# A change to a kernel

A Trainium2 kernel in raw Bass. Each change is traced through the code before it is run; then its result is given, and at the end why.

## The inputs

From the reference program:

~~~python
D_MODEL = 1024
BATCH = 1
SEQ = 256
DEPTH = 2
HEAD_DIM = 64
ROPE_DIM = HEAD_DIM // 4
ROPE_THETA = 500000.0
NORM_EPS = 1e-6
NEG = -1e30
BAND_BLOCK = 128
MAX_POS_OFFSET = 4096
NSA_HEADS = D_MODEL // HEAD_DIM
NSA_KV_HEADS = 4
NSA_GROUP = NSA_HEADS // NSA_KV_HEADS
CMP_BLOCK = 32
CMP_STRIDE = 16
CMP_HIDDEN = 4 * HEAD_DIM
SEL_BLOCK = 64
SEL_TOPN = 8
FORCE_SCORE = 1e4
WIN = 512
NSA_Q_CHUNK = 64
NSA_IN = NSA_HEADS * HEAD_DIM + 6 * NSA_KV_HEADS * HEAD_DIM + 3 * NSA_HEADS
DIL_PATTERNS = ((128, 1), (512, 4), (2048, 16))
N_DIL = len(DIL_PATTERNS)
DIL_HEADS = D_MODEL // HEAD_DIM
DIL_IN = N_DIL * 3 * DIL_HEADS * HEAD_DIM
D_FF = ((8 * D_MODEL + 3 * 256 - 1) // (3 * 256)) * 256
N_NSA_LAYERS = (DEPTH + 1) // 2
N_DIL_LAYERS = DEPTH // 2
kernel_name = 'hybrid_nsa_dilated_swiglu_trunk'
_drawn_inputs = setup_inputs
def setup_inputs(seed: int = 0) -> dict:
    key = jax.random.key(seed)
    ks = jax.random.split(key, 20)
    f32 = jnp.float32
    def nrm(k, shape, fan_in):
        return jax.random.normal(k, shape, f32) * (fan_in ** -0.5)
    def gain(k, shape):
        return 1.0 + 0.02 * jax.random.normal(k, shape, f32)
    nA, nB = N_NSA_LAYERS, N_DIL_LAYERS
    x = jax.random.normal(ks[0], (BATCH, SEQ, D_MODEL), f32)
    positions = (jax.random.randint(ks[1], (BATCH, 1), 0, MAX_POS_OFFSET, jnp.int32)
                 + jnp.arange(SEQ, dtype=jnp.int32)[None, :])
    return {
        'x': x,
        'positions': positions,
        'norm_mix_pre': gain(ks[2], (DEPTH, D_MODEL)),
        'norm_mix_post': gain(ks[3], (DEPTH, D_MODEL)),
        'norm_ffn_pre': gain(ks[4], (DEPTH, D_MODEL)),
        'norm_ffn_post': gain(ks[5], (DEPTH, D_MODEL)),
        'ffn_w_gu': nrm(ks[6], (DEPTH, D_MODEL, 2 * D_FF), D_MODEL),
        'ffn_w_down': nrm(ks[7], (DEPTH, D_FF, D_MODEL), D_FF),
        'nsa_w_in': nrm(ks[8], (nA, D_MODEL, NSA_IN), D_MODEL),
        'nsa_cmp_pos': 0.1 * jax.random.normal(ks[9], (nA, CMP_BLOCK, HEAD_DIM), f32),
        'nsa_cmp_wk1': nrm(ks[10], (nA, CMP_BLOCK * HEAD_DIM, CMP_HIDDEN), CMP_BLOCK * HEAD_DIM),
        'nsa_cmp_wk2': nrm(ks[11], (nA, CMP_HIDDEN, HEAD_DIM), CMP_HIDDEN),
        'nsa_cmp_wv1': nrm(ks[12], (nA, CMP_BLOCK * HEAD_DIM, CMP_HIDDEN), CMP_BLOCK * HEAD_DIM),
        'nsa_cmp_wv2': nrm(ks[13], (nA, CMP_HIDDEN, HEAD_DIM), CMP_HIDDEN),
        'nsa_w_o': nrm(ks[14], (nA, NSA_HEADS * HEAD_DIM, D_MODEL), NSA_HEADS * HEAD_DIM),
        'dil_w_in': nrm(ks[15], (nB, D_MODEL, DIL_IN), D_MODEL),
        'dil_w_o': nrm(ks[16], (nB, DIL_HEADS * HEAD_DIM, D_MODEL), DIL_HEADS * HEAD_DIM),
    }
def setup_inputs(seed=0):
    import zlib
    import numpy as np
    out = dict(_drawn_inputs(seed))
    spreads = {}
    factors = {'norm_ffn_post': 3.511}
    for name, (base, spread) in spreads.items():
        noise = np.random.default_rng([zlib.crc32(name.encode()), seed]).standard_normal(out[name].shape)
        drawn = base * np.exp(spread * noise) if base else spread * noise
        out[name] = __import__('jax').numpy.asarray(drawn.astype(out[name].dtype))
    for name, factor in factors.items():
        out[name] = (out[name] * factor).astype(out[name].dtype)
    return out
~~~

## The kernel

This version passes the check below. Parts that the changes do not touch are left out, as marked.

~~~python
from contextlib import ExitStack
import numpy as np
import concourse.bass as bass
from concourse import mybir
ALU = mybir.AluOpType
ACT = mybir.ActivationFunctionType
AX = mybir.AxisListType.X
F32 = mybir.dt.float32
F32R = mybir.dt.float32r
BF16 = mybir.dt.bfloat16
I32 = mybir.dt.int32
P = 128
D = 1024
S = 256
MT = S // P
KT = D // P
DH = 64
H = D // DH
HK = 4
G = H // HK
FF = 2816
FJ = FF // 256
EPS = 1e-6
NEG = -1e30
SCALE = DH ** -0.5
ROT = DH // 4
THETA = 500000.0
CMP, STRIDE = 32, 16
NC = (S - CMP) // STRIDE + 1
PIECE = 2048
XT_PITCH = S + 16
RING = 7
PAIRS_NSA = MT * H // 2
AHEAD = 3
TWO_PI = 6.283185307179586
MAGIC = 12582912.0
INF = 3.0e38
RS_MAGIC, RS_A, RS_K = float(0x5F210000), 1.207094421068867, 1.3861413103946667
N_CMPKV, N_SEL, N_WIN, N_Q0, N_W1, N_Q1, N_NSAO = 0, 2, 4, 6, 8, 10, 12
N_FFN0 = 16
FFN_PIECES = 3 * FJ
N_DIL = N_FFN0 + FFN_PIECES
N_DILO = N_DIL + 36
N_FFN1 = N_DILO + 4
N_END = N_FFN1 + FFN_PIECES
DIL_G = 4
DIL_N = 384
QK, V01, V2 = "qk", "v01", "v2"
def dil_chunks(g):
    qk = [(QK, p) for p in range(3)]
    if g == 0:
        return qk + [(V01, 0), (V2, 0)]
    return [(V01, 0)] + [(V2, 0)] * (g == 2) + qk
class Tile:
    def __init__(self, e, g, chunk, kind, pat, m, qk_no):
        self.e, self.g, self.chunk, self.kind, self.pat, self.m, self.qk_no = e, g, chunk, kind, pat, m, qk_no
def dil_tiles():
    tiles, chunk, qk_no = [], 0, 0
    for g in range(DIL_G):
        kinds = dil_chunks(g)
        order = [(i, m) for i in range(len(kinds)) for m in range(MT)]
        if g == 0:
            order[1], order[2] = order[2], order[1]
        for i, m in order:
            kind, pat = kinds[i]
            tiles.append(Tile(len(tiles), g, chunk + i, kind, pat, m, qk_no if kind == QK else None))
            qk_no += kind == QK
        chunk += len(kinds)
    return tiles
TILES = dil_tiles()
LAST_E = len(TILES)
N_TURNS = sum(x.kind == QK for x in TILES)
def pair_start(g, t):
    slots = [2 * x.e for x in TILES if x.g == g + 1]
# ... lines 75 to 80 stand in the diff
    def __add__(self, k):
        return Piece(self.n0 + k)
    @property
    def slot(self):
        return self.n0 % RING
    def loaded(self):
        return 16 * (self.n0 // RING + 1)
    @property
    def woven(self):
        if N_DIL <= self.n0 < N_DILO:
            return True
        for first in (N_FFN0, N_FFN1):
            k = self.n0 - first
            if 0 <= k < FFN_PIECES - 1:
                return k < 2 or (k - 2) % 3 < 2
        return False
    @property
    def split_no(self):
        return self.n0 - 2 if self.n0 >= N_Q1 else self.n0
    def halves(self, k):
        return 2 * self.split_no + k
def view(t, off, dims, p0=0, n=P):
    width = int(np.prod(t.shape[1:]))
    return bass.AP(t, p0 * width + off, [[width, n]] + [list(d) for d in dims])
def build(nc, x, positions, norm_mix_pre, norm_mix_post, norm_ffn_pre, norm_ffn_post, ffn_w_gu,
          ffn_w_down, nsa_w_in, nsa_cmp_pos, nsa_cmp_wk1, nsa_cmp_wk2, nsa_cmp_wv1, nsa_cmp_wv2,
          nsa_w_o, dil_w_in, dil_w_o, out):
    ctx = ExitStack()
    with ctx:
        place = [(int(nc.sbuf_base) + 31) // 32 * 32]
        def sb(name, shape, dt=F32, at=None):
            size = int(np.prod(shape[1:])) * mybir.dt.size(dt)
            if at is None:
                at = place[0]
                place[0] = (at + size + 31) // 32 * 32
            assert at + size <= nc.sbuf_usable_end, name
            return nc.alloc_sbuf_tensor_at(name, shape, dt, offset=at)
        def zone(size):
            at = place[0]
            place[0] = at + size
            return at
        at_hi = place[0]
        w_hi = sb("w_hi", [P, RING, PIECE], F32R)
        w1_k = sb("w1_k", [P, RING, PIECE], at=at_hi)
        at_lo = zone(RING * PIECE * 4)
        w_lo = sb("w_lo", [P, RING, PIECE], F32R, at=at_lo)
        w_raw = sb("w_raw", [P, RING, PIECE], at=at_lo)
        h = sb("h", [P, MT, D])
        at_tmp = zone(MT * D * 4)
        tmp = sb("tmp", [P, MT, D], at=at_tmp)
        probs = sb("probs", [P, 4, 512], at=at_tmp)
        pair = sb("pair", [P, 2, HK, S], at=at_tmp)
        xt_hi = sb("xt_hi", [P, KT, XT_PITCH], F32R)
        xt_lo = sb("xt_lo", [P, KT, XT_PITCH], F32R)
        at_gp = zone(D * 4)
        g_post = sb("g_post", [P, D], at=at_gp)
        w2k = sb("w2k", [P, 2, 2, DH], at=at_gp)
        w2v = sb("w2v", [P, 2, DH], at=at_gp + 1024)
        hid_k = sb("hid_k", [P, 2, 64], at=at_gp + 1536)
        e_hid = sb("e_hid", [P, 256], at=at_gp + 2048)
        gates_t = sb("gates_t", [48, S], at=at_gp + 2048)
        hid_r = sb("hid_r", [P, 256], at=at_gp + 3072)
        rows = [sb("rows_mix", [16, P], at=at_gp + 3072), sb("rows_rest", [32, P], at=at_gp + 3584)]
        at_a = zone(45056)
        q_t = sb("q_t", [P, H // 2, S], at=at_a)
        gw_hi = sb("gw_hi", [P, KT, P], F32R, at=at_a)
        gw_lo = sb("gw_lo", [P, KT, P], F32R, at=at_a + 4096)
        gw_raw = sb("gw_raw", [P, KT, P], at=at_a + 12288)
        qu_t = sb("qu_t", [P, H // 4, S], at=at_a + 8192)
        tb = sb("tb", [P, 16, 2, HK, 16], at=at_a + 12288)
        probs_b = sb("probs_b", [P, 4, 512], at=at_a + 12288)
        k_both = sb("k_both", [P, 2, HK, S], at=at_a + 20480)
        v_nsa = sb("v_nsa", [P, 2, MT, HK * DH], at=at_a + 28672)
        vc_bd = sb("vc_bd", [64, HK, G * DH], at=at_a + 32768)
        pc_t = sb("pc_t", [64, 2 * HK, P], at=at_a + 36864)
        junk_nsa = [sb("junk_nsa0", [P, D], at=at_a + 8192), sb("junk_nsa1", [P, D], at=at_a + 40960)]
        stage_nsa = sb("stage_nsa", [P, MT, 512], at=at_a + 40960)
        qk_t = sb("qk_t", [P, 4, 4, S], at=at_a)
        v0 = sb("v0", [P, 2, MT, 4 * DH], at=at_a + 16384)
        v12 = sb("v12", [P, 3, MT, 2, 4 * DH], at=at_a + 20480)
# ... lines 161 to 228 left out
        def pair_units(g, t):
            return 8 * g + 2 * t, 8 * g + 2 * t + 1
# ... lines 231 to 306 left out
        def _(sp):
# ... lines 308 to 373 left out
            for g in range(DIL_G):
# ... lines 375 to 462 left out
        def _(act):
# ... lines 464 to 727 left out
                    for s in range(2):
                        step(it * 2 + (2 + s), Piece(n0 + 8 + 6 * it + 3 * s))
                j, nx = FJ - 1, Piece(n0 + 3 * FJ - 1)
                split(nx)
                ht_out(j - 1, 1)
                split(nx + 1, (0,))
                silu_step(j, 0)
                split(nx + 1, (1,))
                ht_out(j, 0)
                split(nx + 2, (0,))
                post_squares(b + 1, 0)
                split(nx + 2, (1,))
                silu_step(j, 1)
                ht_out(j, 1)
                if layer == 0:
                    xt_out(2, 0, 0, 1)
                    xt_out(2, 0, 1, 1)
                    h_squares(2, 0)
                post_squares(b + 1, 1)
                split(n0 + FFN_PIECES + 2)
            attend(16)
            split(17, (1,))
            post_squares(1, 0, (0,))
            pt_out_nsa(turns_nsa(15))
            ot_hi_nsa(3, 0, 3)
            pt_out_nsa(turns_nsa(15) + 1)
            post_squares(1, 0, (1,))
            split(18, (0,))
            ot_hi_nsa(3, 3, 4)
            split(18, (1,))
            xt_out(1, 0, 0, 2)
            split(19, (0,))
            xt_out(1, 0, 1, 2)
            split(19, (1,))
            post_squares(1, 1)
            h_squares(1, 0)
            ffn(0, N_FFN0)
            def dil_evac(x):
                act.wait_ge(proj_done[1], x.e + 1)
                b = x.e % 2
                if x.kind == QK:
                    if x.e in (0, 2):
                        act.wait_ge(rs_ready[2], x.m + 1)
                    ins = act.activation(stage_dil[:, x.qk_no % 2, :], bank(b), ACT.Copy, scale=rs[:, x.m:x.m + 1])
                elif x.kind == V01:
                    if x.g == 0 and x.m == 0:
                        act.wait_ge(rs_perm_ready, 2)
                    ins = act.activation(v0[:, x.g % 2, x.m, :], bank(b, 0, 256), ACT.Copy,
                                         scale=rs_perm[:, x.m:x.m + 1])
                    if x.g % 2 == 0:
                        for cls in range(2):
                            ins = act.activation(v12[:, x.g % 3, x.m, cls, :], bank(b, 256, 256), ACT.Copy,
                                                 scale=rs_v[:, 0, cls, x.m:x.m + 1])
                else:
                    for cls in range(2):
                        ins = act.activation(v12[:, (x.g + 1) % 3, x.m, cls, :], bank(b, 256, 256), ACT.Copy,
                                             scale=rs_v[:, 1, cls, x.m:x.m + 1])
                ins.then_inc(proj_out[1], 1)
            def dil_turn_out(x):
                if x.kind != QK:
                    return
                act.wait_ge(turned[1], x.qk_no + 1)
                at = qk_slot(x.g, x.pat) * 4 * S
                src = (2 + x.qk_no % 2) * 512
                for hp in range(2):
                    act.activation(view(qk_t, at + hp * S + 32 * x.m, [[P, 2], [64, 2], [1, 32]]),
                                   view(ps, src + P * hp, [[1, 2], [2, 2], [4, 32]]), ACT.Copy, scale=-SCALE)
                at, src = at + 2 * S, src + 2 * P
                if x.pat == 2 and x.m == 0:
                    act.activation(view(qk_t, at + P - 1, [[S, 2], [P, 2], [1, 1]]),
                                   view(ps, src, [[P, 2], [1, 2], [2, 1]]), ACT.Copy)
                    ins = act.activation(view(qk_t, at, [[S, 2], [P, 2], [1, 63]]),
                                         view(ps, src + 2, [[P, 2], [1, 2], [2, 63]]), ACT.Copy)
                else:
                    ins = act.activation(view(qk_t, at + x.m * 64 - (x.pat == 2), [[S, 2], [P, 2], [1, 64]]),
                                         view(ps, src, [[P, 2], [1, 2], [2, 64]]), ACT.Copy)
                ins.then_inc(turn_out[1], 1)
            def dil_pt_out(w):
                act.wait_ge(pt_psum[1], w + 1)
                act.activation(p_t2[:, w % 2, 0:DIL_N], bank(PT_BANK, 0, DIL_N), ACT.Copy).then_inc(pt_out[1], 1)
# ... lines 808 to 813 stand in the diff
                for g, t in pairs_at(s, 1):
# ... lines 815 to 822 stand in the diff
            n = N_DIL + AHEAD
            split(n)
            dil_evac(TILES[0])
            xt_out(2, 1, 0, 1)
            xt_out(2, 1, 1, 1)
            dil_turn_out(TILES[0])
            dil_evac(TILES[1])
            h_squares(2, 1)
            split(n + 1)
            split(n + 2)
            dil_turn_out(TILES[1])
            dil_evac(TILES[2])
            split(n + 3)
# ... lines 836 to 844 stand in the diff
            def exp_of(t, odd):
                exp_unit(pair_units(3, t)[odd])
            def pt_of(t, odd):
                dil_pt_out(pair_units(3, t)[odd])
            n = N_DILO
            dil_evac(TILES[-1])
            split(n + 3, (0,))
            dil_turn_out(TILES[-1])
            split(n + 3, (1,))
            exp_of(0, 0)
            exp_of(0, 1)
            split(n + 4, (0,))
            exp_of(1, 0)
            pt_of(0, 0)
            exp_of(1, 1)
            pt_of(0, 1)
            split(n + 4, (1,))
            exp_of(2, 0)
            pt_of(1, 0)
            exp_of(2, 1)
            pt_of(1, 1)
            dil_ot_hi(3, 0, P)
            exp_of(3, 0)
            pt_of(2, 0)
            exp_of(3, 1)
            pt_of(2, 1)
            split(n + 5, (0,))
            post_squares(3, 0)
            pt_of(3, 0)
            pt_of(3, 1)
            dil_ot_hi(3, P, P)
            split(n + 5, (1,))
            split(n + 6, (0,))
            xt_out(3, 0, 0, 3)
            split(n + 6, (1,))
            xt_out(3, 0, 1, 3)
            post_squares(3, 1)
            h_squares(3, 0)
            split(n + 7)
            ffn(1, N_FFN1)
        @block.vector
        def _(dve):
            done = [0]
            def link(ins):
                done[0] += 1
                ins.then_inc(dve_step, 1)
                dve.wait_ge(dve_step, done[0])
            def split(n, halves=(0, 1)):
                if isinstance(n, int):
                    n = Piece(n)
                if n.n0 >= N_END:
                    return
                for k in halves:
                    dve.wait_ge(hi_ready, n.halves(k + 1))
                    c = 1024 * k
                    dve.tensor_tensor(w_lo[:, n.slot, c:c + 1024], w_raw[:, n.slot, c:c + 1024],
                                      w_hi[:, n.slot, c:c + 1024].bitcast(F32), ALU.subtract)\
                       .then_inc(lo_ready, 1)
            def rsqrt(totals, dst):
                v, hv, hk, y, t, y15 = (nt[:, i:i + 1] for i in range(6))
                if len(totals) == 1:
                    link(dve.tensor_scalar(v, totals[0], D * EPS, None, ALU.add))
                else:
                    link(dve.scalar_tensor_tensor(v, totals[0], D * EPS, totals[1], ALU.add, ALU.add))
                dve.tensor_scalar(hv, v, -0.5, None, ALU.mult)
                link(dve.tensor_scalar(y.bitcast(I32), v.bitcast(I32), -0.5, RS_MAGIC, ALU.mult, ALU.add))
                link(dve.scalar_tensor_tensor(t, y, hv, y, ALU.mult, ALU.mult))
                dve.tensor_scalar(hk, hv, RS_K * RS_K, None, ALU.mult)
                link(dve.scalar_tensor_tensor(y, t, RS_A, y, ALU.add, ALU.mult))
                dve.tensor_scalar(y15, y, 1.5 * RS_K * float(D) ** 0.5, None, ALU.mult)
                link(dve.scalar_tensor_tensor(t, y, hk, y, ALU.mult, ALU.mult))
                link(dve.scalar_tensor_tensor(t, t, 5.0 / 3.0, t, ALU.add, ALU.mult))
                return dve.scalar_tensor_tensor(dst, t, 1.25, y15, ALU.add, ALU.mult)
            def h_rs(b, m):
                dve.wait_ge(sq_h[b], m + 1)
                rsqrt([ssq[:, m:m + 1]], rs[:, m:m + 1]).then_inc(rs_ready[b], 1)
                dve.wait_ge(rs_ready[b], m + 1)
            def xt_lo_out(b, m, half, gain):
                dve.wait_ge(xt_hi_ready[b], 2 * m + half + 1)
                for k in range(4):
# ... lines 925 to 1266 left out
            def dil_mask(g, t):
                for w in pair_units(g, t):
# ... lines 1269 to 1274 left out
            def dil_norm(g, t, odd):
                norm_unit(pair_units(g, t)[odd])
# ... lines 1277 to 1280 left out
            def dil_attend(s, late):
                if not late:
                    for g, t in pairs_at(s, 1):
                        dil_norm(g, t, 0)
                    for g, t in pairs_at(s, 0):
                        dil_mask(g, t)
                else:
                    for g, t in pairs_at(s, 1):
                        dil_norm(g, t, 1)
                    for g, t in pairs_at(s, 4):
# ... lines 1291 to 1362 left out
        def _(pe):
# ... lines 1364 to 1800 left out
                if layer == 0:
                    turn_h2(0, 0)
                    turn_h2(0, 1)
                down(j, 1, end, last=True)
                owed[0] = 1
            ffn(0, N_FFN0)
            def turn_rs():
                pe.wait_ge(rs_ready[2], 2)
                for m in range(MT):
                    for par in range(2):
                        ins = pe.matmul(ps[64 * m:64 * m + 64, 7, par:par + 1],
                                        view(ident, par, [[2, 64]]), rs[:, m:m + 1], start=True, stop=True)
                ins.then_inc(rs_turned, 1)
            def wrap_rs():
                pe.wait_ge(rs_perm_ready, 1)
                pe.matmul(bank(7, MT, MT), ident[:, 1:P + 1], rs_perm[:, :], start=True, stop=True)\
                  .then_inc(rs_wrapped, 1)
            def dil_gemm(x, mid, need=None):
                if x.e >= 2:
                    pe.wait_ge(proj_out[1], x.e - 1)
                if x.e >= 2 and mixes_until(x.e - 2):
                    pe.wait_ge(v_mixed, mixes_until(x.e - 2))
                if x.kind == V2:
                    pe.wait_ge(xt_padded, 1)
                gemm(x.e % 2, x.m, Piece(N_DIL + 2 * x.chunk), x.m == 0, x.m == 1, done=proj_done[1],
                     cols={QK: None, V01: slice(x.m, S, 2), V2: slice(x.m + 2, S + 2, 2)}[x.kind],
                     need=need, mid=mid)
            def dil_turn(x):
                if x.kind != QK:
                    return
                pe.wait_ge(roped[1], x.qk_no + 1)
                if x.qk_no >= 2:
                    pe.wait_ge(turn_out[1], x.qk_no - 1)
                for k in range(4):
                    ins = turn(2 + x.qk_no % 2, k, stage_dil[:, x.qk_no % 2, P * k:P * k + P])
                ins.then_inc(turned[1], 1)
            def head(g, pat, t, j, c, n, step=1):
                return view(qk_t, (qk_slot(g, pat) * 4 + 2 * t + j // 2) * S + c, [[step, n]],
                            p0=DH * (j % 2), n=DH)
            def dil_scores(g, t):
                (m, hp), ws = dil_unit(t), pair_units(g, t)
                if ws[0] >= 2:
                    pe.wait_ge(masked[1], ws[0])
                for odd, w in enumerate(ws):
                    j = 2 * hp + odd
                    mm(bank(score_bank(w), 0, S), head(g, 0, 0, j, m * P, P), head(g, 0, 1, j, 0, S), True, True)
                for pat in (1, 2):
                    for cls in range(2):
                        for odd, w in enumerate(ws):
                            j, c = 2 * hp + odd, cls if pat == 1 else 1 - cls
                            ins = mm(ps[64 * cls:64 * cls + 64, score_bank(w), 256 + c:DIL_N:2],
                                     head(g, pat, 0, j, m * P + 64 * cls, 64), head(g, pat, 1, j, m * P + c, 64, 2),
                                     True, True)
                            if pat == 2 and cls:
                                ins.then_inc(scores[1], 1)
            def dil_turn_probs(w):
                pe.wait_ge(normed[1], w + 1)
                if w >= 1:
                    pe.wait_ge(pt_out[1], w)
                for k in range(3):
                    ins = turn(PT_BANK, k, probs[:, w % 4, P * k:P * k + P])
                ins.then_inc(pt_psum[1], 1)
            def dil_pv(g, t):
                (m, hp), ws = dil_unit(t), pair_units(g, t)
                if t == 0 and g:
                    pe.wait_ge(ot_ready[1], g)
                pe.wait_ge(pt_out[1], ws[1] + 1)
                c = OT_BANK * 512 + hp * S + m * P
                for mk in range(MT):
                    for odd, w in enumerate(ws):
                        at = (2 * hp + odd) * DH
                        mm(view(ps, c, [[1, 2], [2, 64]], p0=DH * odd, n=DH), v0[:, g % 2, mk, at:at + DH],
                           p_t2[:, w % 2, P * mk:P * mk + P], mk == 0, False, skip_group_check=True)
                for cls in range(2):
                    for odd, w in enumerate(ws):
                        at = (2 * hp + odd) * DH
                        ins = mm(view(ps, c + cls, [[2, 64]], p0=DH * odd, n=DH), v12[:, g % 3, m, cls, at:at + DH],
                                 p_t2[:, w % 2, 256 + 64 * cls:320 + 64 * cls], False, True, skip_group_check=True)
                if t == 3 or (g, t) == (3, 1):
                    ins.then_inc(pv_done[1], 1)
# ... lines 1881 to 1894 stand in the diff
                def mid():
                    dil_attend(2 * e + 1)
                    if e > 4:
                        dil_turn(TILES[e - 1])
                return mid
            dil_gemm(TILES[0], None, need=need(0))
            turn_h2(1, 0)
            turn_h2(1, 1)
            dil_gemm(TILES[1], None)
            dil_turn(TILES[0])
            dil_gemm(TILES[2], None, need=need(1))
            dil_turn(TILES[1])
            dil_gemm(TILES[3], None)
            dil_turn(TILES[2])
            turn_rs()
            for e in range(4, LAST_E):
                dil_attend(2 * e)
                dil_gemm(TILES[e], between(e))
                if e == 4:
                    wrap_rs()
                    dil_turn(TILES[3])
            n = N_DILO
            def o_dil(m, c, kts):
                def need(m, kt):
                    if kt % 2 == 0:
                        pe.wait_ge(ot_ready[1], kt // 2 + 1 + (m if kt == 6 else 0))
                    return ot_home(kt)
                o_part(3, n, m, c, kts, need)
            def probs_of(t, odd):
                dil_turn_probs(pair_units(3, t)[odd])
            o_dil(0, 0, (0, 1, 2))
            dil_turn(TILES[-1])
            o_dil(0, 0, (3, 4, 5))
            pe.wait_ge(turn_out[1], N_TURNS)
            dil_scores(3, 0)
            o_dil(0, 1, (0, 1, 2))
            dil_scores(3, 1)
            o_dil(0, 1, (3,))
            probs_of(0, 0)
            o_dil(0, 1, (4, 5))
            probs_of(0, 1)
            o_dil(1, 0, (0,))
            dil_scores(3, 2)
            o_dil(1, 0, (1,))
            dil_pv(3, 0)
            probs_of(1, 0)
            o_dil(1, 0, (2,))
            probs_of(1, 1)
            o_dil(1, 0, (3, 4))
            dil_scores(3, 3)
            dil_pv(3, 1)
            o_dil(1, 0, (5,))
            probs_of(2, 0)
            o_dil(1, 1, (0,))
            probs_of(2, 1)
            o_dil(0, 0, (6, 7))
            o_dil(0, 1, (6, 7))
            dil_pv(3, 2)
            probs_of(3, 0)
            o_dil(1, 1, (1, 2))
            probs_of(3, 1)
            o_dil(1, 1, (3,))
            dil_pv(3, 3)
            o_dil(1, 1, (4, 5))
            turn_h0(3, 0)
            o_dil(1, 0, (6, 7))
            turn_h0(3, 1)
            o_dil(1, 1, (6, 7))
            ffn(1, N_FFN1)
_IN = ["x", "positions", "norm_mix_pre", "norm_mix_post", "norm_ffn_pre", "norm_ffn_post", "ffn_w_gu",
       "ffn_w_down", "nsa_w_in", "nsa_cmp_pos", "nsa_cmp_wk1", "nsa_cmp_wk2", "nsa_cmp_wv1",
       "nsa_cmp_wv2", "nsa_w_o", "dil_w_in", "dil_w_o"]
def kernel(**inputs):
    import concourse.bacc as bacc
    from concourse.bass_utils import run_bass_kernel_spmd
    nc = bacc.Bacc("TRN2", target_bir_lowering=False, num_devices=1)
    arrays, args = {}, []
    for name in _IN:
        a = np.ascontiguousarray(inputs[name])
        arrays[f"in_{name}"] = a
# ... lines 1975 to 1980 left out
~~~

## The check

Each version is built for the chip and then run in the instruction-level simulator with its race detector on. The run must end, and the outputs must be finite and agree with the reference within bounds. A version can fail by a data race, a semaphore race, a deadlock, NaN or inf, wrong values, a read of memory that it has not written, or a refusal by the build. The simulator fills memory that was never written with NaN and refuses most reads of bytes that still belong to an earlier tile.

## Change 1, to the kernel above

~~~diff
--- before.py
+++ after.py
@@ -75,6 +75,10 @@
     return slots[0] + 2 + (3 if len(slots) == 8 else 4) * t
 def pairs_at(s, phase):
     return [(g, t) for g in range(DIL_G - 1) for t in range(4) if pair_start(g, t) + phase == s]
+def value_phase(g, t):
+    return 3 if t < 3 and pair_start(g, 1) - pair_start(g, 0) == 3 else 4
+def values_at(s):
+    return [(g, t) for g in range(DIL_G - 1) for t in range(4) if pair_start(g, t) + value_phase(g, t) == s]
 class Piece:
     def __init__(self, n0):
         self.n0 = n0
@@ -808,6 +812,9 @@
             def dil_ot_hi(g, c=0, n=S):
                 act.wait_ge(pv_done[1], g + 1 + c // P)
                 act.activation(ot_dst(g, 0, c, n), ot_src(c, n), ACT.Copy).then_inc(ot_hi[1], 1)
+            def dil_odd_out(s):
+                for g, t in pairs_at(s, 3):
+                    dil_pt_out(pair_units(g, t)[1])
             def dil_attend(s):
                 for g, t in pairs_at(s, 0):
                     exp_unit(pair_units(g, t)[0])
@@ -815,8 +822,6 @@
                     exp_unit(pair_units(g, t)[1])
                 for g, t in pairs_at(s, 2):
                     dil_pt_out(pair_units(g, t)[0])
-                for g, t in pairs_at(s, 3):
-                    dil_pt_out(pair_units(g, t)[1])
                 for g, t in pairs_at(s, 4):
                     if t == 3:
                         dil_ot_hi(g)
@@ -836,9 +841,11 @@
             dil_turn_out(TILES[2])
             for e in range(4, LAST_E):
                 k = 2 * TILES[e].chunk + TILES[e].m
+                dil_odd_out(2 * e)
                 dil_evac(TILES[e - 1])
                 split(n + k, (0,))
                 dil_attend(2 * e)
+                dil_odd_out(2 * e + 1)
                 dil_turn_out(TILES[e - 1])
                 split(n + k, (1,))
                 dil_attend(2 * e + 1)
@@ -1881,14 +1888,18 @@
             def dil_attend(s):
                 for g, t in pairs_at(s, 2):
                     dil_turn_probs(pair_units(g, t)[0])
-                for g, t in pairs_at(s, 4):
-                    dil_pv(g, t)
+                for g, t in pairs_at(s, 3):
+                    dil_turn_probs(pair_units(g, t)[1])
+                for g, t in values_at(s):
+                    if value_phase(g, t) == 4:
+                        dil_pv(g, t)
                 for g, t in pairs_at(s, 0):
                     if t == 0:
                         pe.wait_ge(turn_out[1], 6 * (g + 1))
                     dil_scores(g, t)
-                for g, t in pairs_at(s, 3):
-                    dil_turn_probs(pair_units(g, t)[1])
+                for g, t in values_at(s):
+                    if value_phase(g, t) == 3:
+                        dil_pv(g, t)
             def need(m):
                 return lambda half: pe.wait_ge(xt_ready[2], 2 * m + half + 1)
             def between(e):
~~~

### Trace

1. Hunks in the diff's order.
   - `value_phase`, `values_at`: pure Python, choosing the slot of `dil_pv`.
   - ACT `dil_odd_out(s)`: a helper for the odd unit's `dil_pt_out` (PT_BANK to `p_t2[:, 1]`, waits `pt_psum[1]`, increments `pt_out[1]`).
   - ACT `dil_attend`: loses its phase-3 loop.
   - ACT main loop: calls `dil_odd_out(2e)` before `dil_evac(TILES[e-1])` and `dil_odd_out(2e+1)` before `dil_turn_out(TILES[e-1])`.
   - PE `dil_attend`: odd turns come before scores; `dil_pv` (OT_BANK, `v0`, `v12`, `p_t2`, `pv_done[1]`) goes at phase 4 before scores or at phase 3 after them.

2. Slot numbers. `dil_chunks` gives 5, 4, 5 and 4 kinds, hence tiles e=0-9, 10-17, 18-27 and 28-35, with `LAST_E`=36. `pair_start` is 22, 25, 28, 31 for g=0 (first slot 20, 8 slots); 38, 42, 46, 50 for g=1 (36, 10 slots); 58, 61, 64, 67 for g=2. Phase 3 falls at 25, 28, 31, 34; 41, 45, 49, 53; 61, 64, 67, 70. `values_at` gives 25, 28, 31, 35; 42, 46, 50, 54; 61, 64, 67, 71. Each of the twelve pairs has one value slot, and all lie within 8..71, the slots of `range(4, 36)`. `pair_start(g, 1)` is only evaluated for g<3. Nothing is dropped or repeated.

3. Does the ACT cover every odd unit once and in unit order? Iteration e calls `dil_odd_out(2e)` and `dil_odd_out(2e+1)`, so all phase-3 slots are met. Even units go at phase 2 in `dil_attend`. For g=0: unit 0 at 24, 1 at 25, 2 at 27, 3 at 28, and so on. `act.wait_ge(pt_psum[1], w + 1)` thus takes consecutive values and `pt_out[1]` rises by one in the order of w. One engine increments each, so no count is ambiguous.

4. Deadlock at an odd slot, s=25 (e=12, inside the GEMM's `mid`)? The PE issues `dil_turn_probs(1)`, which needs `normed`>=2 and `pt_out`>=1; then `dil_scores(0,1)`, needing `masked`>=2; then `dil_pv(0,0)`, needing `pt_out`>=2. In iteration 12 the ACT does `dil_evac(TILES[11])` (`proj_done`>=12, from the previous GEMM), half a split, `dil_attend(24)` with unit 0 (`pt_psum`>=1, PE slot 24), then `dil_odd_out(25)` needing `pt_psum`>=2. That increment is the unit-1 turn, issued before `dil_pv`. The ACT's `dil_turn_out(TILES[11])` comes after, and so does the PE's `dil_turn` in `mid`. No cycle is visible.

5. Deadlock at an even slot, s=28 (e=14, before `dil_gemm(TILES[14])`)? The PE turns unit 3 (`normed`>=4, `pt_out`>=3), issues scores (0,2), then waits in `dil_pv(0,1)` for `pt_out`>=4. The ACT finished iteration 13 with `dil_attend(27)`, unit 2, met by PE slot 27. It then blocks in `dil_odd_out(28)` until `pt_psum`>=4. The open question is whether the DVE's odd norm for pair (0,1) needs `dil_evac(TILES[13])`, which the ACT now delays. That norm is printed as phase 1, `pairs_at(s, 1)` in the late call for slot 26, one full iteration earlier, with ACT exponentials of slot 26. The DVE's call order is left out, so this rests on late slot 26 being called in iteration 13. The ACT work of iteration 13, both split halves included, precedes the block. Nothing printed closes a cycle.

6. Does the stalled PE withhold anything the ACT needs before that point? Split of piece `N_DIL+3+2*chunk+m` reuses a ring slot seven pieces older, belonging to a chunk two back, whose GEMMs are already issued. `dil_evac(e-1)` needs only GEMM e-1. The `turn_out` counts for scores of t=0 are due at 22, 38 and 58; tiles 5, 17 and 27 are evacuated by ACT iterations 6, 18 and 28, before iterations 11, 19 and 29. These close.

7. Is `p_t2` overwritten while `dil_pv` reads it? It has two halves by `w % 2`. Unit 2's copy at 27 needs `pt_psum`>=3, incremented by a turn issued after `dil_pv(0,0)` at 25. The Trainium skill's TensorE page says matmuls start and complete in program order, so the semaphore on the later turn covers the earlier reads. For g=1, value (1,0) is at 42 and unit 10's turn at 44. For g=0 t=3, value is at 35 and the next even turn at 40. For g=2 t=3, value at 71 precedes group 3's turns.

8. Moving odd turns ahead of the phase-4 values could let an odd turn, and its copy, precede the previous pair's read. Phase-4 value slots are {35,42,46,50,54,71}; none is a phase-3 slot, so no slot contains both. In a phase-3 value slot the turn belongs to the same pair and must come first, which it does: closed.

9. PT_BANK: each turn waits `pt_out[1] >= w`, so the previous unit has been read before the PE writes. The ACT reads after `pt_psum`. The Trainium skill's PSUM page requires keeping two engines off one bank and quadrant; these two semaphores do so in both directions.

10. OT_BANK: the first matmul of a new group waits `ot_ready[1] >= g`. For g=2 it moves from 62 to 61; group 1's last value is at 54, and `dil_ot_hi(1)` follows at ACT phase 4, slot 54, needing `pv_done`>=2. Later group output is not held back by slot 61. `pv_done` is still incremented only at t=3, whose value stays at 35, 54 and 71, matching the unchanged phase-4 readers. Each call starts its accumulation with `mk == 0` and finishes it inside the call, so no other group opens between.

11. Are values present one slot earlier? At 25 the enclosing GEMM 12 has waited `proj_out`>=11 and `mixes_until(10)`; group 0's value tiles are 6-9. At 61, GEMM 30 covers tiles through 28 and group 2's are 18-21. Reuse is safe too: group 2's `v0[:, 0]` evacuation of tile 18 needs `proj_done`>=19, after value slot 35.

12. Score and `probs` reuse: `probs[:, w % 4]` is reused two pairs later, at phase 6 or more, while odd turns remain at phase 3 and only move earlier within a slot. The mask's own waits are left out, but scores of pair t+2 still follow both turns of pair t on the PE. `qk_t` writes follow `turned[1]`, whose order after scores in `mid` is unchanged.

13. Weighing: no certain fault appears. The riskiest new access is `dil_pv` in the same slot as its odd turn, closed by `pe.wait_ge(pt_out[1], ws[1] + 1)` together with the ACT's copy moved ahead of evacuation. The remaining doubt is the unseen DVE order of step 5, which would show as deadlock. The forecast is a pass.

Verdict before the run: it passes the check (chance of passing: 88 in 100).

### Result

The version passed the check. It also gave the right result on a Trainium2 chip.

## Why change 1 passed

A near version deadlocked:

~~~text
DeadlockException: Deadlock detected!
simulate(): machine quiescent with 47 timeline(s) still parked — deadlock:
  core 0 I-1564: parked on SemWait { wait: SyncWait { sync_type: semaphore, id: 199, ant_name: Some("turned1"), wait_mode: sem_ge_imm, wait_value: Some(9), wait_reg: None }, receive_overhead_ns: 8 }
  core 0 I-3349: parked on SemWait { wait: SyncWait { sync_type: semaphore, id: 114, ant_name: Some("hi_ready"), wait_mode: sem_ge_imm, wait_value: Some(132), wait_reg: None }, receive_overhead_ns: 7 }
[cut]
~~~

From that version to this one:

~~~diff
--- before.py
+++ after.py
@@ -813,7 +813,8 @@
                 act.wait_ge(pv_done[1], g + 1 + c // P)
                 act.activation(ot_dst(g, 0, c, n), ot_src(c, n), ACT.Copy).then_inc(ot_hi[1], 1)
-            def dil_attend(s):
+            def dil_odd_out(s):
                 for g, t in pairs_at(s, 3):
                     dil_pt_out(pair_units(g, t)[1])
+            def dil_attend(s):
                 for g, t in pairs_at(s, 0):
                     exp_unit(pair_units(g, t)[0])
@@ -841,7 +842,9 @@
             for e in range(4, LAST_E):
                 k = 2 * TILES[e].chunk + TILES[e].m
+                dil_odd_out(2 * e)
                 dil_evac(TILES[e - 1])
                 split(n + k, (0,))
                 dil_attend(2 * e)
+                dil_odd_out(2 * e + 1)
                 dil_turn_out(TILES[e - 1])
                 split(n + k, (1,))
~~~

The place most likely to break is an odd slot where the PE runs `dil_pv` after the odd turn and the next pair's scores. Inside `mid`, `dil_pv` waits `pe.wait_ge(pt_out[1], ws[1] + 1)` and `dil_turn(TILES[e - 1])` is issued only afterwards. The ACT must therefore copy the odd unit before it waits for that turn. `dil_odd_out(2 * e + 1)` standing before `dil_turn_out(TILES[e - 1])` ensures this.

In the near version the copy sat in `dil_attend(2 * e + 1)`, after `dil_turn_out` and the second half split. Slots 25 and 28 get through: `TILES[11]` is V01, so `dil_turn_out` returns, and at 28 `dil_attend(28)` precedes `dil_turn_out`. Slot 31 (e=15, pair (0,2)) is the first to close the cycle. `TILES[14]` is QK with `qk_no` 8, so the ACT waits `turned[1]` for 9, while the PE waits `pt_out[1]` for 6.

The message shows I-1564 waiting for `turned1` to reach 9, which is the ACT's wait in `dil_turn_out`. I-3349 waits for `hi_ready` at 132, likely on the DVE; that is the second half of piece 49+3+15=67: `split_no` 65, 2·65+2=132. That ACT split stands behind the blocked wait. The rule comes from the code: each engine runs its stream in order. That the even call `dil_odd_out(2 * e)` is also needed is not run.

The trace in hindsight. The forecast was right. Step 4 decided it by noting that the copy stands before `dil_turn_out`, but its slot 25 cannot show the danger, since `TILES[11]` is V01 and takes no turn; slot 31 does.

Step 10 is false: "`pv_done` is still incremented only at t=3". The code has `if t == 3 or (g, t) == (3, 1)`, so (3, 1) increments too.

Step 13 is false for odd slots: "the ACT's copy moved ahead of evacuation". There it follows `dil_evac` and precedes `dil_turn_out`; only the even call precedes evacuation.

Step 5 rested on the left-out DVE call order, and step 12 on left-out mask waits. The pass settles the deadlock doubt in the simulator; the chip run, reported separately, also gave the right result.

To carry over. When a consumer is moved into the same slot as its producer's handshake, check on the other engine that the answering copy precedes every wait for work issued after that consumer, and test a slot whose tile really takes that wait (here QK, not V01).
